# A change to a kernel

A Trainium2 kernel in raw Bass. Each change is traced through the code before it is run; then its result is given, and at the end why.

## The inputs

From the reference program:

~~~python
D_MODEL = 2048
BATCH = 1
SEQ = 256
DEPTH = 1
DEC_BATCH = 8
DEC_SEQ = 8
PAST_LEN = 2048
PAGE_SIZE = 128
MIX = D_MODEL
HEAD_DIM = 64
ATT_WIDTH = MIX // 2
N_HEADS = ATT_WIDTH // HEAD_DIM
SSM_WIDTH = MIX // 4
SSM_GROUP = 16
N_SSM_GROUPS = SSM_WIDTH // SSM_GROUP
SSM_STATE = 64
CONV_CH = MIX // 4
CONV_K = 3
ATT_PATTERNS = ((128, 1), (512, 4), (2048, 16))
ATT_SPAN = 128
ATT_BLOCK = 128
ATT_MAX_WINDOW = 2048
D_FF = -(-8 * D_MODEL // (3 * 256)) * 256
IN_COLS = 3 * ATT_WIDTH + SSM_WIDTH + 3 * CONV_CH
SPLITS = (ATT_WIDTH, 2 * ATT_WIDTH, 3 * ATT_WIDTH, 3 * ATT_WIDTH + SSM_WIDTH,
          3 * ATT_WIDTH + SSM_WIDTH + CONV_CH, 3 * ATT_WIDTH + SSM_WIDTH + 2 * CONV_CH)
DT_MIN = 0.001
DT_MAX = 0.1
RMS_EPS = 1e-6
NEG = -1e30
kernel_name = 'hymba_s5_shortconv_dilated_swa_step'
~~~

The reference program's inputs, by name, type and shape:

~~~text
x_prompt: float32 [1, 256, 2048]
x_sample: float32 [8, 8, 2048]
cache_kv: float32 [1, 8, 2048, 2, 16, 64]
state_conv: float32 [1, 8, 2, 512]
state_ssm_re: float32 [1, 8, 32, 64]
state_ssm_im: float32 [1, 8, 32, 64]
g_mix_norm: float32 [1, 2048]
w_in: float32 [1, 2048, 5120]
ssm_a_re: float32 [1, 32, 64]
ssm_a_im: float32 [1, 32, 64]
ssm_log_dt: float32 [1, 32]
ssm_b_re: float32 [1, 32, 64, 16]
ssm_b_im: float32 [1, 32, 64, 16]
ssm_c_re: float32 [1, 32, 16, 64]
ssm_c_im: float32 [1, 32, 16, 64]
ssm_d: float32 [1, 32, 16]
ssm_w_glu: float32 [1, 512, 512]
ssm_b_glu: float32 [1, 512]
conv_w: float32 [1, 3, 512]
g_out: float32 [1, 2048]
w_out: float32 [1, 2048, 2048]
g_ffn_norm: float32 [1, 2048]
w_gate: float32 [1, 2048, 5632]
w_up: float32 [1, 2048, 5632]
w_down: float32 [1, 5632, 2048]
g_final: float32 [2048]
~~~

## The kernel

This version passes the check below. Parts that the changes do not touch are left out, as marked.

~~~python
import math
from contextlib import ExitStack
import concourse.bass as bass
import numpy as np
from concourse import mybir
ALU = mybir.AluOpType
ACT = mybir.ActivationFunctionType
AX = mybir.AxisListType
F32 = mybir.dt.float32
F32R = mybir.dt.float32r
I32 = mybir.dt.int32
ds = bass.ds
P = 128
D_MODEL, SEQ, DEC_BATCH, DEC_SEQ, PAST_LEN = 2048, 256, 8, 8, 2048
# ... lines 15 to 17 left out
ATT_WIDTH = N_HEADS * HEAD_DIM
# ... lines 19 to 22 left out
D_FF = 5632
# ... lines 24 to 52 left out
U_IN, U_DOWN = D_MODEL // 256, D_FF // 256
N_IN = IN_COLS // 512 * U_IN
N_OUT = D_MODEL // 512 * U_IN
N_GU = 2 * D_FF // 512 * U_IN
# ... lines 57 to 63 left out
SCAN0, SCAN1, SCAN2, SCAN_END = 24, 36, 43, 65
# ... lines 65 to 118 left out
    def __call__(self, ins, wait=True):
# ... lines 120 to 129 left out
def build(nc, a, o):
    with ExitStack() as ctx:
# ... lines 132 to 205 left out
        sall = upper.take("sall", [P, 4, KW])
        ptk = upper.take("ptk", [P, 4, KW])
        qst = upper.take("qst", [P, 2, NF, 32])
        mask = upper.take("mask", [P, KQ])
        mask_new = upper.take("mask_new", [P, NEW_W])
        vn = upper.take("vn", [P, ATT_WIDTH])
        osb = upper.take("osb", [P, 2 * P])
        quads = upper.take("quads", [P, 4, 4])
        psums = upper.take("psums", [P, 2, 4])
        sums_at = upper.take("sums_at", [P, 4, 4])
        sums_all = upper.take("sums_all", [P, 4])
        static = upper.pos
        bt = upper.take("bt", [P, 2, NC, P])
        cmat = upper.take("cmat", [P, 2, ST, 32])
        ho = upper.take("ho", [P, 2, ST, STEP1])
        wglu = at("wglu", [P, NC, SSM_WIDTH], F32, static)
        cu = at("cu", [P, NC, CL], F32, static)
        ctmp = at("ctmp", [P, SEQ], F32, static + 4 * NC * CL)
        early = Region(ZEND, ZEND + 4 * KV_ROOM + 2 * 4 * NT)
        sq_first = early.take("sq_first", [P, KT, NT])
        btmp = early.take("btmp", [P, 4, ST, 32])
        hbs = [hb, hb_odd, hb_third, hb_more]
        params = Region(early.end, early.end + 16 * KW)
        par = params.take("par", [P, 15 + 1, ST])
        pari = params.take("pari", [P, ST], I32)
        h0 = params.take("h0", [P, 2, ST, DEC_BATCH])
        ptmp_made = params.take("ptmp_made", [P, 2, SEQ])
        bmat = at("bmat", [P, 2, ST, 32], F32, params.end)
        xadd = at("xadd", [P, 4, NT], F32, END - 8 * TILE)
        hh = at("hh", [P, FT, NT], F32R, H0)
        hl = at("hl", [P, FT, NT], F32R, H0 + FT * TILE)
        hm = at("hm", [P, FT, NT], F32, H0 + FT * TILE)
        hu = at("hu", [P, FT, NT], F32, H0)
        sq = at("sq", [P, KT, NT], F32, H0 + (FT + KT) * TILE)
        ps = ctx.enter_context(nc.psum_tensor("ps", [P, 8, 512], F32))
        names = """vec_in ident_in halo_in b_in mask_in pmask_in c_in h0_in glu_in
        state_stored k_stored v_stored conv_stored stored
        ones_set sq_ready sq_added sq_used pool_sq var_ready root_ready rstd_step rstd_ready m_hi m_lo
        x_norm r_hi r_lo x_tile half_in half_next warmed hi_first lo_first cf_ready sq_joined sq_paired roots_ready rstd_spread rstd_copied
        w_hi w_lo unit_done bank_done z_done x_done free0 free1 x_att
        den_ready den_turned sin_ready sin_done bt_ready bt_done bt_moved c_ready early_done keep_ready
        q_zero q_ready k_used s_masked s_max no_new s_spread s_top s_bias p_exp p_turned new_masked vn_zero
        p_sums s_sum s_inv v_used vn_done vn_moved
        o_scaled o_turned o_moved late_done late_added
        vs_done vs_moved ps_done ps_masked ps_max pp_exp pp_norm ppt_done ppt_moved po_done po_moved
        tab_ready tab_copied dec_ready x_proj x_moved x_rot x_scan ssm_h c_done y_acc state_done y_glu glu_done glu_sig y_gated
        a_hi a_lo a_gain u_turned hb_pair
        conv_taps cu_ready conv_kept conv_done m_ready pool_step dve_step
        h_gate h_ready h_hi h_lo last_bank x_last sq_tile y_gain y_first y_ready x_first""".split()
        names += [f"x_in{i}" for i in range(U_IN)] + [f"x_back{i}" for i in range(4)]
        names += [f"raw_in{i}" for i in range(RAW)] + [f"kv_in{i}" for i in range(KV)]
        S = {n: ctx.enter_context(nc.semaphore(n)) for n in names}
        RAW_IN = [S[f"raw_in{i}"] for i in range(RAW)]
        KV_IN = [S[f"kv_in{i}"] for i in range(KV)]
        FREE = [S["free0"], S["free1"]]
        rstd4 = rstd[:].rearrange("p (a n) -> p a n", a=1).to_broadcast([P, 4, NT])
        GEMMS = {"gu": (a["w_gu"], N_IN + N_OUT, D_FF // 512, U_IN, 2),
                 "dn": (a["w_dn"], N_IN + N_OUT + N_GU, 2, U_DOWN, 2 + D_FF // 512)}
        def weight(u):
            if u < N_IN:
                return a["w_in"][8 * BLOCKS[u // 8] + u % 8, :, :]
            u -= N_IN
            if u < 16:
                return a["w_out"][8 * (u % 8 // 2) + (6, 0)[u // 8] + u % 2, :, :]
            return a["w_out"][8 * ((u - 16) // 4) + 2 + u % 4, :, :]
        def kv_place(n):
            if KV_FROM[n] is None:
                return raw[:, RAW - 1, :]
            return kv[:, KV_FROM[n]:KV_FROM[n] + kv_size(KV_ORDER[n][0], KV_ORDER[n][2])]
        def group_of(u):
            if u < N_IN:
                return u // 8, 8, u % 8
            return N_IN // 8 + (u - N_IN) // 2, 2, u % 2
        Y_DVE = ((4, 1), (5, 1), (6, 2), (8, 2), (10, 2), (12, 2), (14, 2))
        Y_POOL = ((0, 2), (2, 2))
        TOKENS = (0, P, NT - P)
        three = lambda t: t[:, 0:3]
        def first_bank(group):
            return 4 if group == 1 else 0
        def is_last(u):
# ... lines 286 to 292 stand in the diff
        def scan_parts(s):
            return [(i, part) for i in range(ST) for part in range(5) if scan_slot(i, part) == s]
        def projected(s):
            return [i for i in range(ST) if scan_slot(i - (i < PAIRED and i % 2), 0) == s]
        def state_bank(i):
            if i >= PAIRED:
                return slice(5, 7)
            return slice(4, 6) if i % 2 else slice(6, 8)
        def batches(s, step):
            return [b for b in range(DEC_BATCH) if START_OF[b] + step == s]
        def prompt_pair(s, step):
            r, odd = divmod(s - PROMPT0, 2)
            return [r] if 0 <= r < NF and odd == step else []
        GLU0 = PROMPT0 + 5
        def turn_order(r):
            return (0, 1)
        def fills(s):
            middle, end = [], []
            for i in range(ST):
                if scan_slot(i, 4) + 2 == s and i % 4 == 3:
                    end.append((5, ("y", i // 4)))
            for i in projected(s):
                middle += [(bank, ("x", i)) for bank in range(8)[state_bank(i)]]
            for r in prompt_pair(s, 0):
                middle += [(6, ("ps", r, 0)), (7, ("ps", r, 1))]
            if GLU0 <= s < GLU0 + NC:
                middle.append((5, ("glu", s - GLU0)))
            if s == SUM_SSM:
                middle.append((5, ("sum", 1)))
            if s == SUM_CONV:
                middle.append((5, ("sum", 2)))
            for b in batches(s, OUTPUT):
                if b >= LATE:
                    end.append((4, ("turn", b)))
            for step in range(KS):
                for b in batches(s, step):
                    end.append((7, ("score", b, step)))
            for b in batches(s, VALUES):
                end.append((4, ("av", b)))
            for r in prompt_pair(s - 2, 0):
                end.append((5, ("po", r)))
            for r in prompt_pair(s, 1):
                end += [(6, ("ppt", r, 0)), (7, ("ppt", r, 1)), (5, ("vs", r))]
            if s == BT_SLOT:
                end += [(6, ("bt", 0)), (7, ("bt", 1))]
            if s == VN_SLOT:
                end.append((6, ("vn", 0)))
            for b in range(LATE):
                if s == LATE_SLOTS[b]:
                    end.append((6, ("late", b)))
                if s == LATE_SLOTS[b] + 1:
                    end.append((6, ("turn", b)))
            return middle, end
        KV_ORDER, KV_SLOT = [], []
        for s in range(SLOTS):
            here = [("k", b, NP * i + part) for i in range(KS) for b in batches(s, i) for part in range(NP)]
            here += [("v", b, j) for b in range(DEC_BATCH) for j in range(KEY_TILES) if value_slot(b, j) == s]
            KV_ORDER += here
            KV_SLOT += [s] * len(here)
        KV_AT = {key: n for n, key in enumerate(KV_ORDER)}
        def kv_size(kind, i):
            return 512 * (K_PARTS[i % NP][1] - K_PARTS[i % NP][0]) if kind == "k" else ATT_WIDTH
        KV_FROM, KV_AFTER, held, in_raw, pos = [], [], [], None, 0
        for n, (kind, _, i) in enumerate(KV_ORDER):
            size = kv_size(kind, i)
            if kind == "v" and (in_raw is None or n - in_raw >= KV - 1):
                KV_FROM.append(None)
                KV_AFTER.append([] if in_raw is None else [in_raw])
                in_raw = n
                continue
            if pos + size > KV_ROOM:
                pos = 0
            KV_AFTER.append([m for m, lo, hi in held if lo < pos + size and hi > pos])
            held = [x for x in held if x[0] not in KV_AFTER[n]] + [(n, pos, pos + size)]
            KV_FROM.append(pos)
            pos += size
        KV_DONE = []
        for n in range(len(KV_ORDER)):
            KV_DONE.append(max([KV_DONE[n - 1] if n else -1] + KV_AFTER[n]))
        assert all(KV_DONE[n] >= n - KV for n in range(len(KV_ORDER)))
        TURNS = sorted(range(DEC_BATCH), key=lambda b: LATE_SLOTS[b] + 1.5 if b < LATE else START_OF[b] + OUTPUT)
        def released(key):
            kind = key[0]
            return {"y": lambda: ("y_acc", key[1] + 1),
                    "x": lambda: ("x_moved", key[1] + 1),
                    "ps": lambda: ("ps_masked", 4 * key[1] + 2 * key[2] + 2),
                    "ppt": lambda: ("ppt_moved", 2 * key[1] + turn_order(key[1]).index(key[2]) + 1),
                    "vs": lambda: ("vs_moved", key[1] + 1),
                    "po": lambda: ("po_moved", key[1] + 1),
# ... lines 382 to 388 stand in the diff
                    "late": lambda: ("late_added", key[1] + 1)}[kind]()
        BEFORE, bank_last = {}, {}
        for s in range(SLOTS):
            for part in fills(s):
                for bank, key in part:
                    BEFORE[bank, key] = released(bank_last[bank]) if bank in bank_last else ("z_done", 8)
                    bank_last[bank] = key
        block = ctx.enter_context(nc.Block())
        @block.sync
        def _(sy):
            def unit(u):
                if raw_last(u) is not None:
                    sy.wait_ge(S["w_lo"], RAW + raw_last(u) + 1)
                if u >= RAW_TO and raw_place(u) == RAW - 1:
                    sy.wait_ge(S["v_used"], KEY_TILES * DEC_BATCH)
                sy.dma_start(raw[:, raw_place(u), :], weight(u)).then_inc(RAW_IN[raw_place(u)], 16)
            def load_kv(n):
                if n == 0:
                    sy.wait_ge(S["sq_used"], 1)
                    sy.wait_ge(S["bt_ready"], 3)
                for kind in ("k", "v"):
                    before = [m for m in range(KV_DONE[n] + 1) if KV_ORDER[m][0] == kind]
                    if before:
                        _, b, i = KV_ORDER[before[-1]]
                        if kind == "k":
                            sy.wait_ge(S["k_used"], KS * b + i // NP + 1)
                        else:
                            sy.wait_ge(S["v_used"], KEY_TILES * b + i + 1)
                if KV_FROM[n] is None and not KV_AFTER[n]:
                    sy.wait_ge(S["w_lo"], RAW + RAW_FROM)
                kind, b, i = KV_ORDER[n]
                if kind == "k":
                    c0, c1 = K_PARTS[i % NP]
                    src = a["ck"][KN * b + c0:KN * b + c1, :, 512 * (i // NP):512 * (i // NP) + 512].rearrange("c p n -> p c n")
                    sy.dma_start(kv_place(n).rearrange("p (c n) -> p c n", n=512), src).then_inc(KV_IN[n % KV], 16)
                else:
                    sy.dma_start(kv_place(n), a["cv"][KEY_TILES * b + i, :, :]).then_inc(KV_IN[n % KV], 16)
            def load_x(c):
                sy.dma_start(x1[:, 4 * c:4 * c + 4, :], a["xt"][:, 4 * c:4 * c + 4, :]).then_inc(S[f"x_back{c}"], 16)
            def at_slot(s):
                if s == 4:
                    sy.dma_start(ident[:], a["consts"][:, 0:P]).then_inc(S["ident_in"], 16)
                    sy.dma_start(halo[:, :, 2:], a["halo"]).then_inc(S["halo_in"], 16)
                    sy.dma_start(bmat[:], a["ssm_b"]).then_inc(S["b_in"], 16)
                if s == 8:
                    sy.dma_start(cmat[:], a["ssm_c"]).then_inc(S["c_in"], 16)
                    sy.dma_start(h0[:], a["state"]).then_inc(S["h0_in"], 16)
                    sy.dma_start(mask[:], a["consts"][:, C_PAST:C_NEW]).then_inc(S["mask_in"], 16)
                    sy.dma_start(mask_new[:], a["consts"][:, C_NEW:C_PROMPT]).then_inc(S["mask_in"], 16)
                if s == 15:
                    sy.wait_ge(S["z_done"], 4)
                    for h in range(2):
                        sy.dma_start(zr[64 * h:64 * h + 64], z[64 - 64 * h:128 - 64 * h, ZU:ZU + NC, :]).then_inc(S["u_turned"], 16)
                if s == PROMPT0 + 4:
                    sy.wait_ge(S["z_done"], 20)
                    sy.dma_start(o["kv"][:, 0:NF, :], z[:, ZK:ZV, :]).then_inc(S["k_stored"], 16)
                if s == PROMPT0 + 8:
                    sy.wait_ge(S["z_done"], 28)
                    sy.dma_start(o["kv"][:, NF:2 * NF, :], z[:, ZV:ZT, :]).then_inc(S["v_stored"], 16)
                if s == PROMPT0 - 3:
                    sy.wait_ge(S["dec_ready"], ST)
                    sy.wait_ge(S["tab_ready"], ST)
                    sy.dma_start(pmask[:], a["consts"][:, C_PROMPT:C_KEEP]).then_inc(S["pmask_in"], 16)
                if s == PROMPT0 + 3:
                    sy.wait_ge(S["c_done"], ST)
                    sy.wait_ge(S["state_done"], ST)
                    sy.dma_start(wglu[:], a["w_glu"]).then_inc(S["glu_in"], 16)
                    sy.dma_start(o["state"], ho[:]).then_inc(S["state_stored"], 16)
                if s == N_IN:
                    sy.wait_ge(S["m_ready"], NC)
                    sy.wait_ge(S["po_done"], 3)
                    load_x(0)
                if s == N_IN + 2:
                    load_x(1)
                if s == PROMPT0 + 17:
                    sy.wait_ge(S["po_done"], NF)
                    sy.wait_ge(S["po_moved"], NF)
                    load_x(2)
                if s == PROMPT0 + 18:
                    load_x(3)
# ... lines 469 to 476 left out
            for j in range(1, U_IN):
# ... lines 478 to 512 left out
        def _(act):
# ... lines 514 to 526 left out
            def normed_high(j):
                for k in range(2 * j, 2 * j + 2):
                    act.wait_ge(S["x_norm"], k + 1)
                    act.wait_ge(S["unit_done"], SPL + U_IN + j + 1)
# ... lines 531 to 661 left out
            for s in range(SLOTS):
                if s + 3 < U_IN:
# ... lines 664 to 681 left out
                if is_last(s) and 2 * U_IN <= s < N_IN:
                    for n in range(3):
                        plain_evict(s, n)
                if s + 3 >= U_IN:
                    high(s + 2)
                if is_last(s) and 2 * U_IN <= s < N_IN:
                    plain_evict(s, 3)
                for j in range(U_IN):
# ... lines 690 to 732 left out
                if s == VN_SLOT:
                    act.wait_ge(S["vn_done"], 1)
                    act.wait_ge(S["vn_zero"], 1)
                    for e in range(2):
                        act.activation(vn[0:64, 512 * e:512 * e + 512], ps[64 * e:64 * e + 64, 6, :], ACT.Copy).then_inc(S["vn_moved"], 1)
# ... lines 738 to 792 left out
            def gu_pair(it):
                for j in range(2 * U_IN):
# ... lines 795 to 797 left out
                    if j == U_IN + 3:
                        silu(it)
            for j in range(2 * U_IN):
# ... lines 801 to 807 left out
                if j == U_IN + 1:
                    root(4)
                if j == U_IN + 3:
# ... lines 811 to 849 left out
        def _(dve):
# ... lines 851 to 1053 left out
            for s in range(SLOTS):
                if s + 3 < U_IN:
# ... lines 1056 to 1061 left out
                if is_last(s) and (s == 2 * U_IN - 1 or s >= N_IN):
# ... lines 1063 to 1075 left out
                if is_last(s) and (s == 2 * U_IN - 1 or s >= N_IN):
# ... lines 1077 to 1083 left out
                if s + 3 >= U_IN:
                    low(s + 2)
                for j in range(U_IN):
                    if NORM_AT[j] + 1 == s:
                        normed_low(j)
                for j in range(U_IN):
# ... lines 1090 to 1104 left out
                if s in (12, 13, 14):
                    for n in ((0,), (1,), (2, 3))[s - 12]:
                        evict(U_IN - 1, n)
# ... lines 1108 to 1203 left out
            def gate_scaled(it):
                dve.wait_ge(S["unit_done"], it * (2 * U_IN) + (SPL + N_IN + N_OUT + U_IN))
                v.tensor_tensor(hm[:, ds(it * 4, 4), :], ps[:, 0:4, 0:NT], rstd4, ALU.mult).then_inc(FREE[0], 1)
            def up_scaled(it):
                dve.wait_ge(S["unit_done"], it * (2 * U_IN) + (SPL + N_IN + N_OUT + 2 * U_IN))
# ... lines 1209 to 1218 left out
            def gu_pair(it):
                for j in range(2 * U_IN):
# ... lines 1221 to 1227 left out
                    if j == U_IN + 1:
# ... lines 1229 to 1236 left out
            for j in range(2 * U_IN):
                if j == U_IN + 1:
                    variance(7, KT, 5)
                if j == U_IN + 2:
# ... lines 1241 to 1250 left out
                if j == U_IN + 2:
# ... lines 1252 to 1299 left out
        def _(pool):
# ... lines 1301 to 1330 left out
            g_.memset(vn[:], 0.0).then_inc(S["vn_zero"], 1)
# ... lines 1332 to 1461 left out
        def _(pe):
# ... lines 1463 to 1468 left out
            def fill(bank, *key):
                name, value = BEFORE[bank, key]
# ... lines 1471 to 1519 left out
            def values(b, j):
# ... lines 1521 to 1523 left out
                if j == KEY_TILES - 1 and b >= LATE:
                    pe.wait_ge(S["vn_moved"], 2)
                    weigh(4, ptk[:, :, KQ:KW], vn, False, False)
# ... lines 1527 to 1593 left out
            def end(s):
# ... lines 1595 to 1620 left out
                if s == VN_SLOT:
                    pe.wait_ge(S["z_done"], 28)
                    fill(6, "vn", 0)
# ... lines 1624 to 1628 left out
                for b in range(LATE):
                    if s == LATE_SLOTS[b]:
                        fill(6, "late", b)
                        pe.wait_ge(S["vn_moved"], 2)
                        pe.wait_ge(S["p_turned"], b + 1)
                        weigh(6, ptk_late[b], vn, True, True).then_inc(S["late_done"], 1)
# ... lines 1635 to 1637 left out
            def inner_unit(u, j, b0):
                pe.wait_ge(S["w_hi"], u + 1)
                for src in (whi, wlo):
                    if src is wlo:
                        pe.wait_ge(S["w_lo"], RAW + u + 1)
                    for n in range(4):
                        for kk in range(2):
                            k = 2 * j + kk
                            if n == 0 and u < U_IN:
                                pe.wait_ge(S["m_lo"], k + 1)
                            if n == 0 and 2 * U_IN <= u < 3 * U_IN:
# ... lines 1649 to 1656 left out
            def unit(u):
# ... lines 1658 to 1664 left out
                for n in range(4):
# ... lines 1666 to 1673 left out
                    for kk in range(2):
# ... lines 1675 to 1681 left out
                        if n == 0 and (u < U_IN or u >= N_IN):
                            pe.wait_ge(S["m_lo"], ready)
                        if n == 0 and 2 * U_IN <= u < 3 * U_IN:
# ... lines 1685 to 1800 left out
            unit_by_bank(N_IN + N_OUT + U_IN, 4, (xh, xl), 5)
# ... lines 1802 to 1828 left out
def kernel(x_prompt, x_sample, cache_kv, state_conv, state_ssm_re, state_ssm_im, g_mix_norm, w_in, ssm_a_re, ssm_a_im,
# ... lines 1830 to 1846 left out
    ins["w_gu"] = np.stack([x.reshape(-1, U_IN, P, UNIT) for x in (gate, up)], axis=1).reshape(-1, P, UNIT)
# ... lines 1848 to 1886 left out
~~~

## The check

Each version is built for the chip and then run in the instruction-level simulator with its race detector on. The run must end, and the outputs must be finite and agree with the reference within bounds. A version can fail by a data race, a semaphore race, a deadlock, NaN or inf, wrong values, a read of memory that it has not written, or a refusal by the build. The simulator fills memory that was never written with NaN and refuses most reads of bytes that still belong to an earlier tile.

## Change 1, to the kernel above

~~~diff
--- before.py
+++ after.py
@@ -286,7 +286,7 @@
             _, n, j = group_of(u)
             return j == n - 1
         TURN_SLOTS = [first + TURN for first in START_OF]
-        SCAN_TIME = [0 if s % U_IN == U_IN - 2 else 10 if s in TURN_SLOTS else 10 if s < SCAN1 else 12 if s < SCAN2 else 19 for s in range(SCAN_END)]
+        SCAN_TIME = [0 if s % U_IN == U_IN - 2 else 10 if s in TURN_SLOTS else 13 if s < SCAN1 else 14 if s < SCAN2 else 19 for s in range(SCAN_END)]
         def scan_slot(i, part):
             start = sum(SCAN_TIME[SCAN0:]) * (5 * i + part) // (5 * ST)
             return next(s for s in range(SCAN0, SCAN_END) if sum(SCAN_TIME[SCAN0:s + 1]) > start)
@@ -382,7 +382,7 @@
                     "glu": lambda: ("glu_sig", key[1] + 1),
                     "sum": lambda: ("var_ready", key[1] + 1),
                     "bt": lambda: ("bt_moved", key[1] + 1),
-                    "vn": lambda: ("vn_moved", key[1] + 1),
+                    "vn": lambda: ("vn_moved", 2),
                     "av": lambda: ("o_scaled", key[1] + 1),
                     "turn": lambda: ("o_moved", 4 * (TURNS.index(key[1]) + 1)),
                     "score": lambda: ("s_masked", KS * key[1] + key[2] + 1) if key[2] < KS - 1 else ("new_masked", key[1] + 1),
~~~

### Trace

1. Diff, in order.
 - Hunk 1 rewrites `SCAN_TIME`. Weights become 13 (was 10) for `s < SCAN1`, and 14 (was 12) for `s < SCAN2`. Weights 0 at `s % U_IN == U_IN - 2`, 10 at `TURN_SLOTS` and 19 afterwards stay. It reaches `scan_slot`, `scan_parts`, `projected`, the "x" fills of banks 4 to 7 and the "y" fills of bank 5, and through them `BEFORE`.
 - Hunk 2 changes what the fill after ("vn", 0) in bank 6 waits for: `vn_moved` 2 instead of 1. No buffer, shape or semaphore is new.

2. Does `scan_slot` still find a slot for each part? `U_IN` = 2048 // 256 = 8, so slots 30, 38, 46, 54 and 62 weigh 0. Ignoring `TURN_SLOTS` (`START_OF` and `TURN` are left out), the old total is 11·10 + 6·12 + 19·19 = 543. The new one is 11·13 + 6·14 + 19·19 = 588. Part 0 has start 0, and slot 24 gives at least 10 > 0. The last part has start = total·(5·ST−1) // (5·ST), below the total, so `next` always finds a slot no later than 64. No StopIteration arises.

3. How far do parts move? Before slot 36 the old share is 110/543 = 20.3 %, the new 143/588 = 24.3 %. Before slot 43 it is 182/543 = 33.5 % against 227/588 = 38.6 %. `ST` is left out; if it is 16 there are 80 parts, so about 3 to 4 more parts fall before each of these slots, and parts in the middle move earlier by up to three slots. The tail: part 78 starts about 14.7 before the total, inside slot 64 (weight 19), and part 77 about 22 before, in slot 63. The old numbers, 13.6 and 20.4, give the same slots. Work at the end, "glu" at `GLU0` and the `c_done`/`state_done` waits at `PROMPT0 + 3`, therefore sees no later scan on this count.

4. Do the engines disagree about the moved slots? All derive them from the same `scan_slot`, `scan_parts` and `projected` at build time. `fills(s)` rebuilds `BEFORE` from the same functions: `BEFORE[bank, key] = released(bank_last[bank])`. A moved "x" or "y" thus takes the release of its new predecessor, and `fill` looks that pair up by key. The table follows the schedule; it holds no stale slot number.

5. Is any release count wrong once neighbours change? Candidates are those that count more than one increment per key. "ps" uses 4·r + 2·e + 2, "turn" uses 4·(index + 1), and "vn" was 1. The producer of `vn_moved` is `for e in range(2): act.activation(vn[0:64, ...], ps[64 * e:64 * e + 64, 6, :], ACT.Copy).then_inc(S["vn_moved"], 1)`, so it ends at 2. With 1, the next fill of bank 6 could write while the second ScalarE copy still reads partitions 64 to 127. The Trainium skill's PSUM page says a TensorE write and a ScalarE read in one bank and quadrant collide. Hunk 2's value 2 closes that, whichever key follows.

6. Can a wait for 2 hang? The two copies wait for `vn_done` 1 and `vn_zero` 1. `vn_zero` comes from the GpSimd memset of `vn`, and `vn_done` from PE's own "vn" fill, which precedes the next bank 6 fill in PE order. Later users already wait for it: "late" has `pe.wait_ge(S["vn_moved"], 2)` and `values` has the same. The wait is reachable by the increments shown, with both from one engine.

7. Can a moved projection fall inside an open group? An odd `i < PAIRED` fills banks 4 and 5; "av" holds bank 4 from `VALUES` until `o_scaled`. Were an "x" placed between the first and last value product of one batch, PE would wait for `o_scaled`, which needs later PE work, and would hang. `START_OF`, `VALUES`, `value_slot` and `PAIRED` are left out, so this is not shown. The slots with scores in bank 7 release per step through `s_masked`, which spans no open group by the printed keys. The suspicion stays open as a possibility only.

8. Do earlier projections or scans outrun their inputs? The first part stays at slot 24, and the inputs load at slots 4 to 15: `b_in`, `c_in`, `h0_in`, `u_turned`. The consumer waits are left out. A moved slot changes position on each queue, while semaphores carry the data order; nothing printed ties a scan count to a slot. `load_kv` order uses `START_OF` and `value_slot`, not `scan_slot`, so `KV_DONE` and its assert are unaffected. `wglu` still overlays `bt` and `cmat` behind `c_done` and `state_done` = `ST`.

9. Space and shapes: no `take` or `at` changes, so no build limit moves.

10. Weighing: hunk 2 makes the release exact, and hunk 1 is a rebalancing carried into `BEFORE`. The riskiest access is an "x" projection into bank 6 straight after "vn", closed by `"vn": lambda: ("vn_moved", 2)`. The remaining risk is a hang from a projection landing inside the bank 4 value group, or a moved order in unseen engine code. The forecast is a pass.

Verdict before the run: it passes the check (chance of passing: 71 in 100).

### Result

The version passed the check. It also gave the right result on a Trainium2 chip.

## Why change 1 passed

A near version failed with a data race:

~~~text
PsumBankConflict: PSUM bank conflict (core 0): PE WRITE(ps) and the earlier Activation READ(ps) both use PSUM bank 6, partitions 64-95, and nothing orders them: the earlier instruction is Activation instruction #267 and engine PE is only synchronized with Activation instructions through #266.
Prior Instruction I-1989 : ACT Activation out=[dt.float32@vn_104_set+512:[[1024, 64], [1, 512]]] in=[dt.float32@ps_set+265216:[[4096, 64], [1, 512]], 0, 1, 0] func=ActivationFunctionType.Copy  update:S[vn_moved]++1
[cut]
~~~

From that version to this one:

~~~diff
--- before.py
+++ after.py
@@ -383,5 +383,5 @@
                     "sum": lambda: ("var_ready", key[1] + 1),
                     "bt": lambda: ("bt_moved", key[1] + 1),
-                    "vn": lambda: ("vn_moved", key[1] + 1),
+                    "vn": lambda: ("vn_moved", 2),
                     "av": lambda: ("o_scaled", key[1] + 1),
                     "turn": lambda: ("o_moved", 4 * (TURNS.index(key[1]) + 1)),
~~~

`SCAN_TIME` moves scan parts, and with them the "x" and "y" fills, to other slots. `BEFORE` is rebuilt from the same functions, so each fill takes the release of its new predecessor in the bank. That holds only if each release count means the bank is fully read.

Bank 6 after ("vn", 0) was the weak place. ScalarE empties it with two copies, `for e in range(2)`, each adding 1 to `vn_moved`. The changed line `"vn": lambda: ("vn_moved", 2)` waits for both.

The near version differs from this one only in that line, with `key[1] + 1` = 1. Its message names a PE write and the Activation read of partitions 64-95 in bank 6, writing `vn` at +512: the copy with `e` = 1. PE was synchronized only through #266, while the read is #267.

The message does not name the PE fill; it is likely an "x" projection moved behind "vn". In the earlier kernel the value 1 stood too. There the next bank 6 writer was likely ("late", b), whose own `pe.wait_ge(S["vn_moved"], 2)` covered it, but the slots that would prove it are left out.

The rule comes from the message and the skill's PSUM page: accesses by two engines to one bank and quadrant must be ordered.

The trace in hindsight. The forecast was right. Step 5 decided it: it found two increments of `vn_moved` and the second copy's partitions 64 to 127, which the near version's message confirms.

Step 8 is false in "nothing printed ties a scan count to a slot": at `s == PROMPT0 + 3` sync waits for `c_done` and `state_done` at `ST`, and at `s == PROMPT0 - 3` for `dec_ready` and `tab_ready` at `ST`.

The sums 543 and 588 recount correctly, but step 3 guessed `ST` as 16 and steps 2 and 3 set `TURN_SLOTS` aside. Step 7 rested on left-out `START_OF`, `VALUES` and `PAIRED`; the pass settles its doubt, a hang in bank 4, for this schedule. Step 8's consumer waits were left out too. Step 7 is also loose on bank 7: by the printed "score" line, only the steps before `KS - 1` release through `s_masked`, and the last one releases through `new_masked`.

To carry over. When a change reorders which fill follows another in a PSUM bank, recount every release value against all increments its reader makes, since a count that is one copy short may have been covered by the old successor's own wait.
